# A change to a kernel

A Trainium2 kernel in raw Bass. Each change is traced through the code before it is run; then its result is given, and at the end why.

## The inputs

From the reference program:

~~~python
D_MODEL = 1024
BATCH = 1
SEQ = 256
DEPTH = 2
GRID_W = 64
CTX_LEN = 256
HEAD_DIM = 64
A_HEADS = 8
A_KV_HEADS = 2
A_WINDOW = 128
A_BLOCK = 128
B_HEADS = 8
NA_ROWS = 8
NA_COLS = 16
QA_W = A_HEADS * HEAD_DIM
KVA_W = A_KV_HEADS * HEAD_DIM
QKVB_W = B_HEADS * HEAD_DIM
EVEN_SPLITS = (QA_W, QA_W + KVA_W, QA_W + 2 * KVA_W, QA_W + 2 * KVA_W + QKVB_W, QA_W + 2 * KVA_W + 2 * QKVB_W)
EVEN_IN = QA_W + 2 * KVA_W + 3 * QKVB_W
EVEN_OUT = (A_HEADS + B_HEADS) * HEAD_DIM
C_HEADS = 16
C_Q_RANK = 384
C_KV_RANK = 256
C_NOPE = 64
C_ROPE = 32
C_V = 64
C_IN = C_Q_RANK + C_KV_RANK + C_ROPE
C_OUT = C_HEADS * C_V
Q_BLOCK = 128
D_FF = 4 * D_MODEL
N_EVEN = (DEPTH + 1) // 2
N_ODD = DEPTH // 2
ROPE_THETA = 10000.0
NORM_EPS = 1e-6
NEG_INF = -1e30
DEPTH_2 = 1
EPS = 1e-6
DN_HEADS = 4
DN_DK = 128
DN_DV = 128
DN_KEY = DN_HEADS * DN_DK
DN_VAL = DN_HEADS * DN_DV
DN_CONV = 3
CHUNK = 64
SC_WIDTH = 512
SC_CONV = 3
FN_GROUPS = 4
FN_GROUP_DIM = 128
N_BRANCH = 3
def setup_inputs(seed=0):
    out = dict(first_inputs(seed))
    for name, value in second_inputs(seed + 1).items():
        if name != "x":
            out[name + "_2"] = value
    return out
def setup_inputs(seed=0):
    import zlib
    import numpy as np
    out = dict(_drawn_inputs(seed))
    spreads = {}
    factors = {'norm_mix': 6.616,
     'a_q_norm': 8.0,
     'a_k_norm': 8.0,
     'a_sink': 8.0,
     'b_q_norm': 8.0,
     'b_k_norm': 8.0,
     'b_rpb': 8.0,
     'o_qa_norm': 8.0,
     'o_kva_norm': 6.375,
     'o_qn_nope': 8.0,
     'o_qn_rope': 8.0,
     'o_kn_nope': 8.0,
     'o_kn_rope': 8.0,
     'ctx_2': 52.552,
     'c_ctx_2': 64.0,
     'b_mod_2': 4.518,
     'norm1_g_2': 8.0,
     'dn_a_log_2': 3.57,
     'dn_dt_bias_2': 2.796,
     'dn_onorm_g_2': 200.0,
     'b_gate_2': 22.071,
     'norm2_g_2': 64.0,
     'final_g_2': 28.005,
     'w_fn_out_2': 5.574}
    for name, (base, spread) in spreads.items():
        noise = np.random.default_rng([zlib.crc32(name.encode()), seed]).standard_normal(out[name].shape)
        drawn = base * np.exp(spread * noise) if base else spread * noise
        out[name] = jnp.asarray(drawn.astype(out[name].dtype))
    for name, factor in factors.items():
        out[name] = (out[name] * factor).astype(out[name].dtype)
    return out
~~~

## The kernel

This version passes the check below. Parts that the changes do not touch are left out, as marked.

~~~python
from contextlib import ExitStack
import numpy as np
import concourse.bass as bass
from concourse import mybir
F32 = mybir.dt.float32
F32R = mybir.dt.float32r
ALU = mybir.AluOpType
ACT = mybir.ActivationFunctionType
AX = mybir.AxisListType
P = 128
D = 1024
DC = D // P
# ... lines 13 to 18 left out
HD = 64
EVEN_HEADS = 16
MLA_HEADS = 16
MLA_QK = 96
# ... lines 23 to 25 left out
DN_HEADS = 4
# ... lines 27 to 46 left out
SHARED, N_SHARED = columns([("ident", P), ("ones", P), ("eps", 1), ("stack", 2)])
C0, N_C0 = columns([("pair", P), ("rot", P), ("cos", LAT), ("sin", LAT), ("window", 2 * LAT), ("near", 2 * LAT)])
# ... lines 49 to 52 left out
def rope_tables(dims):
# ... lines 54 to 57 left out
    cos, sin = np.zeros((dims, LAT)), np.zeros((dims, LAT))
    swap = np.zeros((dims, dims))
    for part, pos in enumerate((t // GRID, t % GRID)):
        ang = pos[None, :].astype(np.float32) * inv[:, None].astype(np.float32)
        for second in range(2):
            rows = part * half + second * quarter + np.arange(quarter)
            cos[rows], sin[rows] = np.cos(ang), np.sin(ang)
# ... lines 65 to 67 left out
    return cos, sin, swap
def const_arrays():
    i, j = np.arange(P)[:, None], np.arange(P)[None, :]
    shared = np.zeros((P, N_SHARED), np.float32)
    shared[:, SHARED["ident"]] = i == j
# ... lines 73 to 77 left out
    cos, sin, swap = rope_tables(HD)
    c0[:, C0["cos"]], c0[:, C0["sin"]] = np.tile(cos, (2, 1)), np.tile(sin, (2, 1))
    c0[:, C0["rot"]] = np.kron(np.eye(2), swap).T
# ... lines 81 to 92 left out
    cos, sin, swap = rope_tables(32)
    c1[:64, C1["cos96"]] = 1.0
    c1[64:96, C1["cos96"]], c1[64:96, C1["sin96"]] = cos, sin
    rot = np.zeros((P, MLA_QK))
    rot[64:96, 64:96] = swap.T
    c1[:, C1["rot96"]] = rot
# ... lines 99 to 108 left out
    tok = np.concatenate([np.cos(ang), np.sin(ang)], 1) / 16.0
    c2[:, C2["dft_tok"]] = tok.reshape(2, P, 2 * LAT).transpose(1, 0, 2).reshape(P, 4 * LAT)
    ang = 2 * np.pi * ((i * j) % P) / P
    c2[:, C2["dft_cos"]], c2[:, C2["dft_nsin"]] = np.cos(ang) / P ** 0.5, -np.sin(ang) / P ** 0.5
    return {"shared": shared, "c0": c0, "c1": c1, "c2": c2}
WEIGHTS = {
# ... lines 115 to 117 left out
    "odd_in": (D, 512, 1), "odd_in_b": (D, 160, 1), "uq": (Q_RANK, 768, 2), "ukv": (KV_RANK, 1024, 2),
# ... lines 119 to 124 left out
def build(nc, dram, out):
    with ExitStack() as ctx:
# ... lines 127 to 129 left out
        def sem(name):
            if name not in sems:
                sems[name] = ctx.enter_context(nc.semaphore(name))
            return sems[name]
        slab_at = -(-nc.sbuf_base // 32) * 32
        slab = sb("slab", DC * TOK + ARENA)
# ... lines 136 to 153 left out
        ident = shared[:, SHARED["ident"]]
# ... lines 155 to 183 left out
        prob = [take(TOK) for _ in range(4)]
        probT = [take(TOK) for _ in range(3)]
# ... lines 186 to 193 left out
        prob1 = [take(TOK) for _ in range(4)]
        probT1 = [take(TOK) for _ in range(3)]
# ... lines 196 to 225 left out
        kT = take(DN_HEADS, TOK)
        qT = take(DN_HEADS, LAT)
        vT = take(DN_HEADS, TOK)
# ... lines 229 to 237 left out
        beta, gl, G, tG, eG, eGL, eKD, nG, nbeG = (take(4, 8) for _ in range(9))
# ... lines 239 to 244 left out
        diagG, zA, zB, zC = slots(0, 2), slots(2, 2), slots(4, 2), work[:, 6 * 512:7 * 512]
# ... lines 246 to 249 left out
        Xb, VN, KD, BV, S = ([work[:, (2 * n + d) * 512:(2 * n + d + 1) * 512] for d in range(2)] for n in range(5))
# ... lines 251 to 263 left out
        def filled(eng, tag):
            b, _, n = groups[tag]
            eng.wait_ge(psum_filled[b], n + 1)
        def drained(eng, tag):
            b, n, _ = groups[tag]
            eng.wait_ge(psum_drained[b], n + 1)
# ... lines 270 to 307 left out
        ATT = {
            "even": dict(units=even_units(), scale=HD ** -0.5, prob=prob, probT=probT, width=TOK, lag=3),
# ... lines 310 to 316 left out
        def even_items():
            return [dict(tag=("even", i), rows=slice(0, P), w=TOK, mat=k0("pair"), scale=1.0,
                         outs=[(slice(0, P), par("gain_even")[:, i:i + 1], qk[:, i, :])]) for i in range(13)]
        def q_items():
            return [dict(tag=("uq", i), rows=slice(0, MLA_QK), w=LAT, mat=k1("mean96")[0:MLA_QK, :], scale=1.0,
# ... lines 322 to 327 left out
        def kr_items():
            return [dict(tag=("kr", 0), rows=slice(64, 96), w=TOK, mat=k1("mean96")[64:96, 64:96], scale=1.0,
                         outs=[(slice(64, 96), par("gain_kr")[64:96, :], krope[64:96, :])])]
        ITEMS = {"even": even_items(), "uq": q_items(), "uk": k_items(), "kr": kr_items()}
        ROPE = {
            "even": ([qk[:, c, 0:LAT] for c in (0, 1, 2, 3, 12)], slice(0, P), k0("rot"), k0("cos"), k0("sin"), rtmp,
                     [("even", c) for c in (0, 1, 2, 3, 12)]),
            "uq": ([q1[0:MLA_QK, i, :] for i in range(MLA_HEADS)], slice(0, MLA_QK), k1("rot96")[0:MLA_QK, :],
                   k1("cos96"), k1("sin96"), rtmp1, [("uq", i) for i in range(MLA_HEADS)]),
            "kr": ([krope[64:96, 0:LAT]], slice(64, 96), k1("rot96")[64:96, 64:96],
                   k1("cos96"), k1("sin96"), rtmp1, [("kr", 0)]),
# ... lines 339 to 344 left out
        def _(pe):
# ... lines 346 to 364 left out
            def take_block(name, blk):
# ... lines 366 to 368 left out
                rows, cols, _ = WEIGHTS[name]
# ... lines 370 to 391 left out
            def split_linear(name, blocks, hi, lo, width, tag, before=None):
                rows, cols, _ = WEIGHTS[name]
# ... lines 394 to 423 left out
            def ada_turn():
# ... lines 425 to 429 left out
                for mi in range(4):
# ... lines 431 to 434 left out
                    ins = nc.tensor.transpose(b[:, 2 * mi:2 * mi + 2], ada_row[0:2, 0, mi * P:(mi + 1) * P],
                                              ident[0:2, 0:2])
# ... lines 437 to 495 left out
            def rope(name, i):
                acts, rows, swap, _, _, _, src = ROPE[name]
                pe.wait_ge(sem(f"{name}_scaled"), src[i][1] + 1)
                t = (name, "rot", i)
                b = open_group(t)
                close(mm(b[rows, 0:LAT], swap, acts[i], start=True, stop=True), t)
            def attention(name):
# ... lines 503 to 505 left out
                for i in range(n + lag + 1):
                    if i < n:
# ... lines 508 to 511 left out
                        if u["bias"] is not None:
                            ins = mm(b[:, 0:LAT], ident, u["bias"], start=False, stop=True)
                        close(ins, t)
                    if name == "even" and i in ada_steps:
                        ada_part()
                    if lag <= i < n + lag:
# ... lines 518 to 522 left out
                        for kt in range(u["n"] // P):
                            ins = nc.tensor.transpose(b[:, kt * P:(kt + 1) * P],
                                                      a["prob"][j % 4][:, kt * P:(kt + 1) * P], ident)
# ... lines 526 to 537 left out
                    if name == "even" and i in ada_steps:
# ... lines 539 to 561 left out
            items = ITEMS["even"]
            for blk in range(3):
                w = take_block("even_in", blk)
                for mi in range(4):
                    i = blk * 4 + mi
                    product(("even", i), DC, lambda k: w[:, k, mi * P:(mi + 1) * P], lambda k: h[:, k, :],
                            before=h_ready("mix0") if i == 0 else None)
                    if mi == 3:
                        release_block(("even", i))
                    if i:
                        mean_of("even", i - 1)
            w = take_block("even_in_a", 0)
            product(("even", 12), DC, lambda k: w[:, k, 0:P], lambda k: h[:, k, :])
            mean_of("even", 11)
            for t in range(4):
                product(("va", t), DC, lambda k: h[:, k, t * P:(t + 1) * P], lambda k: w[:, k, P:2 * P], width=P)
                if t == 1:
                    mean_of("even", 12)
            release_block(("va", 3))
            w = take_block("even_in", 3)
            for t in range(4):
                product(("vb", t), DC, lambda k: h[:, k, t * P:(t + 1) * P], lambda k: w[:, k, :])
                rope("even", t)
            release_block(("vb", 3))
            rope("even", 4)
# ... lines 587 to 591 left out
            attention("even")
            linear("even_out", lambda k: h[:, k, :], TOK,
                   lambda k: drained(pe, ("even", "o", k)))
# ... lines 595 to 617 left out
            product(("kr", 0), DC, lambda k: w[:, k, P:P + 32], lambda k: h[:, k, :], rows=slice(64, 96))
            release_block(("kr", 0))
            mean_of("kr", 0)
            pe.wait_ge(sem("cq_scaled"), 3)
            for blk in range(2):
                w = take_block("uq", blk)
                for hi in range(8):
                    i = blk * 8 + hi
                    product(("uq", i), 3, lambda k: w[:, k, hi * MLA_QK:(hi + 1) * MLA_QK], lambda k: cq[:, k, :],
                            rows=slice(0, MLA_QK), width=LAT)
                    if hi == 7:
                        release_block(("uq", i))
                    if i:
                        mean_of("uq", i - 1)
                    if i >= 3:
                        rope("uq", i - 3)
            mean_of("uq", 15)
            rope("kr", 0)
            w = take_block("ukv", 0)
            pe.wait_ge(sem("ckv_scaled"), 2)
            for i in range(8):
                product(("uk", i), 2, lambda k: w[:, k, i * P:(i + 1) * P], lambda k: ckv[:, k, :])
                if i < 3:
                    rope("uq", 13 + i)
# ... lines 642 to 651 left out
            pe.wait_ge(sem("uq_roped"), MLA_HEADS)
# ... lines 653 to 670 left out
            def tokens_first(name, src, ready):
                for t in range(4):
                    pe.wait_ge(sem(ready), 4)
                    b = open_group((name, t))
                    for hd in range(DN_HEADS):
                        ins = nc.tensor.transpose(b[:, hd * P:(hd + 1) * P], src[:, hd, t * P:(t + 1) * P], ident)
# ... lines 677 to 702 left out
            for t in range(4):
                b = open_group(("G", t))
                mm(b[:, 0:4], k2("until0"), gl[:, t, 0:4], start=True, stop=True)
                mm(b[:, 4:8], k2("until1"), gl[:, t, 4:8], start=True, stop=True)
                close(mm(b[:, 8:16], ones, gl[:, t, :], start=True, stop=True), ("G", t))
# ... lines 708 to 717 left out
            def heads(tag, lhsT, rhs, which=None):
                b = open_group(tag, which)
                for hd in range(DN_HEADS):
                    ins = mm(b[:, hd * P:(hd + 1) * P], lhsT(hd), rhs(hd), start=True, stop=True)
                close(ins, tag)
            def hs(hd):
                return slice(hd * P, (hd + 1) * P)
            def level_products(n):
                li, t = divmod(n, 4)
                pe.wait_ge(sem("XR_ready"), n + 1)
                drained(pe, ("u", li, t))
                heads(("tt", li, t), lambda hd: XR[:, t, hs(hd)], lambda hd: ubuf[:, n % 2, hs(hd)])
                if li < len(LEVELS) - 1:
                    heads(("ti", li, t), lambda hd: ubuf[:, n % 2, hs(hd)], lambda hd: XR[:, t, hs(hd)])
            for n in range(8):
                t, d = divmod(n, 2)
                pe.wait_ge(sem("diag"), n + 1)
                b = open_group(("Gb", d, t))
                close(mm(b[:, :], ones, diagG[:, d, :], start=True, stop=True), ("Gb", d, t))
# ... lines 737 to 744 left out
            for li in range(len(LEVELS)):
                for t in range(4):
# ... lines 747 to 749 left out
                    heads(("u", li, t), lambda hd: lev[:, n % 3, hs(hd)], lambda hd: YR[:, n % 3, hs(hd)])
# ... lines 751 to 753 left out
            for s in range(4):
                for d in range(2):
                    t = SCAN[d][s]
                    n = 2 * s + d
                    if s:
                        drained(pe, ("S", d, s - 1))
                        heads(("ks", d, s), lambda hd: kT[:, hd, t * P:(t + 1) * P], lambda hd: S[d][:, hs(hd)])
                    if t < 2:
                        heads(("o1", d, s), lambda hd: qT[:, hd, t * P:(t + 1) * P], lambda hd: S[d][:, hs(hd)])
                    if s == 0:
                        pe.wait_ge(sem("TT_ready"), 8)
                for d in range(2):
# ... lines 766 to 768 left out
                    heads(("vn", d, s), lambda hd: TT[d][:, t, hs(hd)], lambda hd: Xb[d][:, hs(hd)])
                for d in range(2):
# ... lines 771 to 773 left out
                    if s < 3:
                        pe.wait_ge(sem("KD_ready"), n + 1)
                        heads(("S", d, s), lambda hd: KD[d][:, hs(hd)], lambda hd: VN[d][:, hs(hd)])
                    if t < 2:
                        heads(("o2", d, s), lambda hd: attnT[:, 2 * d + t, hs(hd)], lambda hd: VN[d][:, hs(hd)])
                if s < 3:
                    ada_step()
            for t in range(2):
                pe.wait_ge(sem("o_ready"), t + 1)
                b = open_group(("oT", t))
                for hd in range(DN_HEADS):
                    ins = nc.tensor.transpose(b[:, hs(hd)], otok[:, t, hs(hd)], ident)
# ... lines 786 to 812 left out
        def raw_part(q):
            n, at, size, _ = parts[q]
# ... lines 815 to 833 left out
        def _(sp):
            def load(dst, src, s):
                sp.dma_start(dst, src).then_inc(sem(s), 16)
            load(params[:, :], dram["params"], "consts_in")
            for n, (name, blk, tag) in enumerate(stream):
# ... lines 839 to 844 left out
                rows, cols, _ = WEIGHTS[name]
# ... lines 846 to 848 left out
        def _(act):
            A = nc.scalar.activation
            def load(dst, src, s):
                act.dma_start(dst, src).then_inc(sem(s), 16)
# ... lines 853 to 926 left out
            def mlp(name, width, func, end):
                ups = 0
                keep = HIDDEN_CHUNKS[name]
                total = sum(1 for s, _ in mlp_groups(name) if s == "up")
# ... lines 931 to 952 left out
            def attention(name):
# ... lines 954 to 956 left out
                for i in range(n + lag + 1):
                    if name == "even":
# ... lines 959 to 972 left out
                    if name == "even":
# ... lines 974 to 988 left out
            for i in range(13):
                item_square("even", i)
                if i:
                    item_root("even", i - 1)
            for t in range(4):
                copy_out(("va", t), v0[:, t, 512:640], P)
                if t == 1:
                    item_root("even", 12)
            for t in range(4):
                copy_out(("vb", t), v0[:, t, 0:512])
            attention("even")
# ... lines 1000 to 1019 left out
            item_square("kr", 0)
            drained(act, ("cq", 2))
            item_root("kr", 0)
            filled(act, ("kr", "mean", 0))
            for i in range(16):
                item_square("uq", i)
                if i == 1:
                    drained(act, ("kr", 0))
                    drained(act, ("ckv", 1))
                if i:
                    item_root("uq", i - 1)
            item_root("uq", 15)
            for i in range(8):
                if i == 0:
                    filled(act, ("uq", "mean", 15))
                item_square("uk", i)
                if i == 1:
                    drained(act, ("uq", 15))
# ... lines 1038 to 1069 left out
            for i in range(9):
                if i < 8:
                    src = kT[:, i, :] if i < 4 else qT[:, i - 4, :]
# ... lines 1073 to 1076 left out
                    A(sq[:, i % 2, 0:width], src, ACT.Square).then_inc(sem("l2_sq"), 1)
# ... lines 1078 to 1089 left out
            act.wait_ge(sem("G_parts"), 1)
            A(eG, G, ACT.Exp).then_inc(sem("G_exp"), 1)
# ... lines 1092 to 1100 left out
            for t in range(4):
                for d in range(2):
                    n = 2 * t + d
                    act.wait_ge(sem("zA"), n + 1)
                    for hd in range(DN_HEADS):
                        ins = A(zA[:, d, hd * P:(hd + 1) * P], zA[:, d, hd * P:(hd + 1) * P], ACT.Exp,
                                bias=G[:, t, 4 * d + hd:4 * d + hd + 1], scale=-1.0)
                    ins.then_inc(sem("decayA"), 1)
                    if t < 2:
                        act.wait_ge(sem("zB"), n + 1)
                        for hd in range(DN_HEADS):
# ... lines 1112 to 1118 left out
            for n in range(4 * len(LEVELS)):
                li, t = divmod(n, 4)
                if n >= 2:
                    pl, pt = divmod(n - 2, 4)
# ... lines 1123 to 1162 left out
        def _(dve):
            V = nc.vector
            count = [0]
            def link(ins):
                count[0] += 1
                ins.then_inc(sem("vector_chain"), 1)
                dve.wait_ge(sem("vector_chain"), count[0])
            ada = [0]
            def ada_turn():
# ... lines 1172 to 1176 left out
                V.tensor_tensor(mod[n][:, cols, :], bank(t)[:, 0:8].rearrange("p (m s) -> p m s", s=SIDES),
                                par(f"ada_b{n}").rearrange("p (m s) -> p m s", s=SIDES)[:, cols, :], ALU.add)\
                    .then_inc(free(t), 1)
            def ada_gains(n, at):
# ... lines 1181 to 1183 left out
                link(V.scalar_tensor_tensor(out=gains[n][:, 8 * at:8 * at + 8, :],
                                            in0=mod[n][:, 8 + 24 * at:16 + 24 * at, :], scalar=1.0,
                                            in1=g[:, 8 * at:8 * at + 8, :], op0=ALU.add, op1=ALU.mult))
            def norm(name, width, n, at):
                drained(dve, (name, "ss"))
                link(V.reciprocal(root[:, 0, 0:width], root[:, 0, 0:width]))
                for c in range(DC):
                    for s in range(width // LAT):
                        cols = slice(s * LAT, (s + 1) * LAT)
                        V.scalar_tensor_tensor(out=h[:, c, cols], in0=x[:, c, cols],
                                               scalar=gains[n][:, at + c, s:s + 1], in1=root[:, 0, cols],
                                               op0=ALU.mult, op1=ALU.mult).then_inc(sem(f"{name}_m"), 1)
            def residual(name, n, at, width):
                for c in range(DC):
                    t = (name, c)
                    filled(dve, t)
                    for s in range(width // LAT):
                        cols = slice(s * LAT, (s + 1) * LAT)
                        ins = V.scalar_tensor_tensor(out=x[:, c, cols], in0=bank(t)[:, cols],
                                                     scalar=mod[n][:, at + c, s:s + 1], in1=x[:, c, cols],
                                                     op0=ALU.mult, op1=ALU.add)
                    ins.then_inc(free(t), 1)
            def item_scale(name, i):
                it = ITEMS[name][i]
                drained(dve, (name, "mean", i))
                r = root[it["rows"], i % 2, 0:it["w"]]
                link(V.reciprocal(r, r))
                for n, (rows, gain, dst) in enumerate(it["outs"]):
                    ins = V.scalar_tensor_tensor(out=dst, in0=bank(it["tag"])[rows, 0:it["w"]], scalar=gain,
                                                 in1=root[rows, i % 2, 0:it["w"]], op0=ALU.mult, op1=ALU.mult)
                    ins.then_inc(sem(f"{name}_part"), 1)
                dve.wait_ge(sem(f"{name}_part"), (i + 1) * len(it["outs"]))
                V.engine_nop().then_inc(sem(f"{name}_scaled"), 1)
                V.engine_nop().then_inc(free(it["tag"]), 1)
            def rope(name, i):
# ... lines 1219 to 1231 stand in the diff
                sinks = [0]
                lag = a["lag"]
                for i in range(n + lag + 2):
                    if name == "even":
                        if i - 1 in ada_ends[1:]:
                            ada_turn()
                    if i < n:
                        u = units[i]
                        t = (name, "s", i)
                        filled(dve, t)
                        link(V.reduce_max(stat[:, 0, i:i + 1], bank(t)[:, 0:u["n"]], AX.X))
                        if u["sink"] is None:
                            ins = V.tensor_scalar(stat[:, 1, i:i + 1], stat[:, 0, i:i + 1], -a["scale"], None, ALU.mult)
                        else:
                            ins = V.tensor_scalar(stat[:, 1, i:i + 1], stat[:, 0, i:i + 1], -a["scale"],
                                                  nsink[:, u["sink"]:u["sink"] + 1], ALU.mult, ALU.min)
                        ins.then_inc(sem(f"{name}_nb"), 1)
                    if name == "even":
                        split_until(ada_parts_by(i, 1))
                    if 1 <= i < n + 1:
                        j = i - 1
                        u = units[j]
                        drained(dve, (name, "s", j))
                        if u["sink"] is not None:
                            sinks[0] += 1
                            dve.wait_ge(sem("sink_exp"), sinks[0])
                            link(V.tensor_tensor(stat[:, 2, j:j + 1], stat[:, 2, j:j + 1], stat[:, 3, j:j + 1], ALU.add))
                        link(V.reciprocal(stat[:, 2, j:j + 1], stat[:, 2, j:j + 1]))
                        pr = a["prob"][j % 4][:, 0:u["n"]]
                        V.tensor_scalar(pr, pr, stat[:, 2, j:j + 1], None, ALU.mult).then_inc(sem(f"{name}_p"), 1)
                    if name == "even":
                        split_until(ada_parts_by(i, 2))
                    if i >= lag + 2 and units[i - lag - 2]["last"]:
                        c = units[i - lag - 2]["c"]
                        dve.wait_ge(sem(f"{name}_pv"), i - lag - 1)
# ... lines 1267 to 1277 left out
            def split_norm(name, width, n, at):
# ... lines 1279 to 1281 left out
                for c in range(DC + 1):
# ... lines 1283 to 1290 left out
                    if c:
                        for s in range(sides):
                            cols = slice(s * LAT, (s + 1) * LAT)
                            dve.wait_ge(sem(f"{name}_hi"), (c - 1) * sides + s + 1)
                            ins = V.scalar_tensor_tensor(out=h_lo[:, c - 1, cols], in0=sq[:, (c - 1) % 2, cols],
                                                         scalar=mod[n][:, at + c - 1, s:s + 1],
                                                         in1=h_hi[:, c - 1, cols].bitcast(F32),
                                                         op0=ALU.add, op1=ALU.subtract)
# ... lines 1299 to 1301 left out
            def mlp(name, width, end, n):
                total = sum(1 for s, _ in mlp_groups(name) if s == "up")
# ... lines 1304 to 1309 left out
                for step, i in mlp_groups(name):
                    if step == "up":
# ... lines 1312 to 1321 left out
                        V.engine_nop().then_inc(sem(f"{name}_full"), 1)
# ... lines 1323 to 1326 left out
                    else:
# ... lines 1328 to 1330 left out
                        for s in range(width // LAT):
                            cols = slice(s * LAT, (s + 1) * LAT)
                            ins = V.scalar_tensor_tensor(out=x[:, i % 8, cols], in0=bank(t)[:, cols],
                                                         scalar=mod[n][:, 40 + i % 8, s:s + 1], in1=x[:, i % 8, cols],
                                                         op0=ALU.mult, op1=ALU.add)
# ... lines 1336 to 1343 left out
            for _ in range(ADA_START):
                ada_turn()
            ada_gains(0, 0)
            dve.wait_ge(sem("x_in"), 32)
            norm("mix0", TOK, 0, 0)
            dve.wait_ge(sem("near_in"), 16)
            link(V.tensor_scalar(nsink, par("sink"), -1.0, None, ALU.mult))
            for hd in range(8):
                ins = V.scalar_tensor_tensor(out=near[:, hd, :], in0=near[:, hd, :], scalar=HD ** 0.5,
                                             in1=k0("near"), op0=ALU.mult, op1=ALU.add)
            link(ins)
            V.engine_nop().then_inc(sem("near_ready"), 1)
            for i in range(13):
                item_scale("even", i)
            for i in range(5):
                rope("even", i)
            attention("even")
            residual("even_out", 0, 16, TOK)
            ada_turn()
            ada_gains(0, 1)
            split_until(split[0] + PARTS - 1)
            split_norm("mlp0", TOK, 0, 24)
            mlp("mlp0", TOK, parts_before("mlp_down0"), 0)
            ada_turn()
            ada_gains(1, 0)
            dve.wait_ge(sem("c1_in"), 16)
            norm("mix1", TOK, 1, 0)
            for at, (name, n, width, dst) in enumerate((("cq", 3, LAT, cq), ("ckv", 2, TOK, ckv))):
                drained(dve, (name, "ss"))
                link(V.reciprocal(root[:, at, 0:width], root[:, at, 0:width]))
                for i in range(n):
                    t = (name, i)
                    link(V.scalar_tensor_tensor(out=dst[:, i, :], in0=bank(t)[:, 0:width],
                                                scalar=par(f"gain_{name}")[:, i:i + 1], in1=root[:, at, 0:width],
                                                op0=ALU.mult, op1=ALU.mult))
                    V.engine_nop().then_inc(free(t), 1)
                    V.engine_nop().then_inc(sem(f"{name}_scaled"), 1)
            item_scale("kr", 0)
            for i in range(16):
                item_scale("uq", i)
                if i >= 3:
                    rope("uq", i - 3)
            rope("kr", 0)
            for i in range(8):
                if i < 3:
                    rope("uq", 13 + i)
                item_scale("uk", i)
            c1_done = None
            attention("odd")
            residual("odd_out", 1, 16, LAT)
            ada_turn()
            ada_gains(1, 1)
            split_until(split[0] + PARTS - 1)
            split_norm("mlp1", LAT, 1, 24)
            mlp("mlp1", LAT, parts_before("mlp_down1"), 1)
            ada_turn()
            ada_gains(2, 0)
            dve.wait_ge(sem("c2_in"), 16)
            dve.wait_ge(sem("ctx2_in"), 16)
            norm("mix2", TOK, 2, 0)
            for t in range(4):
                filled(dve, ("ba", t))
                V.tensor_copy(gsum[:, t, :], bank(("ba", t))[:, 0:16]).then_inc(free(("ba", t)), 1)
                drained(dve, ("ba", t))
                link(V.tensor_tensor(dtmp[:, 0, t, :], gsum[:, t, 8:16], par("dt_bias"), ALU.add))
            link(V.tensor_scalar(dtmp[:, 2], dtmp[:, 0], -1.0, None, ALU.mult))
            link(V.tensor_tensor(dtmp[:, 1], dtmp[:, 0], dtmp[:, 2], ALU.max))
            V.tensor_scalar(dtmp[:, 0], dtmp[:, 0], 0.0, None, ALU.max).then_inc(sem("ba_dt"), 1)
            dve.wait_ge(sem("ba_dt"), 1)
            dve.wait_ge(sem("gate_parts"), 3)
            link(V.tensor_tensor(dtmp[:, 0], dtmp[:, 0], dtmp[:, 2], ALU.add))
            for t in range(4):
                link(V.scalar_tensor_tensor(out=gl[:, t, :], in0=dtmp[:, 0, t, :], scalar=-1.0,
                                            in1=decay[:, 0:8], op0=ALU.mult, op1=ALU.mult))
            V.engine_nop().then_inc(sem("g_ready"), 1)
            def conv3(dst, src, taps, width, first):
                link(first(dst[:, 0:width], src[:, 0:width], taps[:, 1:2]))
                for tap, d0, s0 in ((0, 1, 0), (2, 0, 1)):
                    o = dst[:, 0:LAT].rearrange("p (r c) -> p r c", c=GRID)[:, :, d0:d0 + GRID - 1]
                    i = src[:, 0:LAT].rearrange("p (r c) -> p r c", c=GRID)[:, :, s0:s0 + GRID - 1]
                    ins = V.scalar_tensor_tensor(out=o, in0=i, scalar=taps[:, tap:tap + 1], in1=o,
                                                 op0=ALU.mult, op1=ALU.add)
                    if width == TOK:
                        o = dst[:, LAT + d0:TOK - 1 + d0]
                        i = src[:, LAT + s0:TOK - 1 + s0]
                        link(ins)
                        ins = V.scalar_tensor_tensor(out=o, in0=i, scalar=taps[:, tap:tap + 1], in1=o,
                                                     op0=ALU.mult, op1=ALU.add)
# ... lines 1432 to 1435 left out
            for i in range(12):
# ... lines 1437 to 1443 left out
                V.engine_nop().then_inc(sem("conv"), 1)
                V.engine_nop().then_inc(free(t), 1)
            sc_taps = par("conv_sc").rearrange("p (c t) -> p c t", t=3)
            def short_conv(i):
                filled(dve, ("sx", i))
                drained(dve, ("scc", i))
                V.tensor_tensor(sc_tmp[:, 0, :], bank(("sx", i))[:, 0:LAT], scx[:, i, :], ALU.mult)\
                    .then_inc(free(("sx", i)), 1)
                drained(dve, ("sx", i))
                conv3(sc_tmp[:, 1, :], sc_tmp[:, 0, :], sc_taps[:, i, :], LAT, scaled)
                link(V.tensor_copy(scx[:, i, :], sc_tmp[:, 1, :]))
            def short_gate(i):
                drained(dve, ("sb", i))
                link(V.tensor_tensor(scx[:, i, :], scx[:, i, :], scb[:, i, :], ALU.mult))
                V.engine_nop().then_inc(sem("sc_ready"), 1)
            for i in range(8):
                name = "k" if i < 4 else "q"
                width = TOK if i < 4 else LAT
                drained(dve, ("l2", i))
                link(V.reciprocal(root[:, i % 2, 0:width], root[:, i % 2, 0:width]))
                a = kT[:, i, :] if i < 4 else qT[:, i - 4, :]
                V.scalar_tensor_tensor(out=a, in0=a, scalar=1.0 if i < 4 else P ** -0.5, in1=root[:, i % 2, 0:width],
                                       op0=ALU.mult, op1=ALU.mult).then_inc(sem(f"{name}_unit"), 1)
            for t in range(4):
                filled(dve, ("G", t))
                V.tensor_copy(gsum[:, t, :], bank(("G", t))[:, 0:16]).then_inc(free(("G", t)), 1)
                drained(dve, ("G", t))
            V.tensor_copy(G, gsum[:, :, 0:8])
            link(V.tensor_copy(tG, gsum[:, :, 8:16]))
            link(V.tensor_scalar(nG, G, -1.0, None, ALU.mult))
            link(V.tensor_tensor(dtmp[:, 0], tG, G, ALU.subtract))
            V.engine_nop().then_inc(sem("G_parts"), 1)
            dve.wait_ge(sem("G_exp"), 3)
            dve.wait_ge(sem("gate_parts"), 3)
            link(V.tensor_tensor(nbeG, beta, eG, ALU.mult))
            link(V.tensor_scalar(nbeG, nbeG, -1.0, None, ALU.mult))
            def hs(hd):
                return slice(hd * P, (hd + 1) * P)
            def by_head(a):
# ... lines 1483 to 1496 stand in the diff
                filled(dve, tg)
                link(V.tensor_tensor(by_head(zA[:, d, :]), by_head(bank(tg)[:, :]), spread(k2(f"off{d}")), ALU.add))
                V.engine_nop().then_inc(sem("zA"), 1)
                if t < 2:
                    link(V.tensor_tensor(by_head(zB[:, d, :]), by_head(bank(tg)[:, :]), spread(k2(f"offT{d}")),
                                         ALU.subtract))
                    V.engine_nop().then_inc(sem("zB"), 1)
                V.engine_nop().then_inc(free(tg), 1)
            def decayed(n):
                t, d = divmod(n, 2)
                tk, tq = ("kk", t), ("qk", t)
                filled(dve, tk)
                dve.wait_ge(sem("decayA"), n + 1)
                dst = Amat[:, t, :] if d == 0 else zC
                for hd in range(DN_HEADS):
                    ins = V.scalar_tensor_tensor(out=dst[:, hs(hd)], in0=bank(tk)[:, hs(hd)],
                                                 scalar=beta[:, t, 4 * d + hd:4 * d + hd + 1], in1=zA[:, d, hs(hd)],
                                                 op0=ALU.mult, op1=ALU.mult)
                link(ins)
                if d:
                    V.engine_nop().then_inc(free(tk), 1)
                    V.tensor_tensor(Amat[:, t, :], Amat[:, t, :], zC, ALU.add).then_inc(sem("A_ready"), 1)
                    dve.wait_ge(sem("A_ready"), t + 1)
                if t < 2:
                    filled(dve, tq)
                    dve.wait_ge(sem("decayB"), n + 1)
# ... lines 1523 to 1538 stand in the diff
                filled(dve, ("tt", li, t))
                V.tensor_tensor(Y[:, t, :], Y[:, t, :], bank(("tt", li, t))[:, :], ALU.subtract)\
                    .then_inc(free(("tt", li, t)), 1)
                if li < len(LEVELS) - 1:
                    filled(dve, ("ti", li, t))
                    dve.wait_ge(sem("XR_ready"), n + 1)
                    V.tensor_tensor(X[:, t, :], X[:, t, :], bank(("ti", li, t))[:, :], ALU.subtract)\
                        .then_inc(free(("ti", li, t)), 1)
            dve.wait_ge(sem("inv_start"), 4)
            for n in range(4 * len(LEVELS)):
                li, t = divmod(n, 4)
                if n >= 3:
                    filled(dve, ("u", *divmod(n - 3, 4)))
                if li:
                    drained(dve, ("tt", li - 1, t))
                V.tensor_tensor(by_head(YR[:, n % 3, :]), by_head(Y[:, t, :]),
                                spread(k2("within")[:, li * P:(li + 1) * P]), ALU.mult).then_inc(sem("YR_ready"), 1)
                if n >= 3:
                    take_off(n - 3)
            for n in range(4 * len(LEVELS) - 3, 4 * len(LEVELS)):
                take_off(n)
            dve.wait_ge(sem("lev_ready"), 4 * len(LEVELS))
            dve.wait_ge(sem("XR_ready"), 4 * len(LEVELS))
            for t in range(4):
                drained(dve, ("tt", len(LEVELS) - 1, t))
                for d in range(2):
                    V.tensor_tensor(by_head(TT[d][:, t, :]), by_head(Y[:, t, :]), spread(k2(f"until{d}")), ALU.mult)\
                        .then_inc(sem("TT_ready"), 1)
            for s in range(4):
                for d in range(2):
                    t = SCAN[d][s]
                    def col(a, hd):
                        return a[:, t, 4 * d + hd:4 * d + hd + 1]
                    if s:
                        filled(dve, ("vn", d, s - 1))
                        filled(dve, ("S", d, s - 1))
# ... lines 1575 to 1577 left out
                    for hd in range(DN_HEADS):
                        ins = V.tensor_scalar(dst[:, hs(hd)], vtok[t][:, hd // 2, (hd % 2) * P:(hd % 2 + 1) * P],
                                              col(beta, hd), None, ALU.mult)
                    link(ins)
                    if s == 0:
                        V.engine_nop().then_inc(sem("X_ready"), 1)
                    if s < 3:
                        for hd in range(DN_HEADS):
                            ins = V.tensor_scalar(KD[d][:, hs(hd)], ktok[:, t, hs(hd)], col(eKD, hd), None, ALU.mult)
                        link(ins)
                        V.engine_nop().then_inc(sem("KD_ready"), 1)
                if s:
                    for d in range(2):
                        t = SCAN[d][s]
                        filled(dve, ("ks", d, s))
                        for hd in range(DN_HEADS):
                            ins = V.scalar_tensor_tensor(out=Xb[d][:, hs(hd)], in0=bank(("ks", d, s))[:, hs(hd)],
                                                         scalar=col(nbeG, hd), in1=BV[d][:, hs(hd)],
                                                         op0=ALU.mult, op1=ALU.add)
                        link(ins)
                        V.engine_nop().then_inc(free(("ks", d, s)), 1)
                        V.engine_nop().then_inc(sem("X_ready"), 1)
                for d in range(2):
                    t = SCAN[d][s]
                    if t < 2:
                        filled(dve, ("o1", d, s))
                        for hd in range(DN_HEADS):
                            ins = V.scalar_tensor_tensor(out=otok[:, t, hs(hd)], in0=bank(("o1", d, s))[:, hs(hd)],
                                                         scalar=col(eG, hd), in1=otok[:, t, hs(hd)],
                                                         op0=ALU.mult, op1=ALU.add)
                        link(ins)
                        V.engine_nop().then_inc(free(("o1", d, s)), 1)
                for d in range(2):
                    t = SCAN[d][s]
                    if s < 3:
                        filled(dve, ("S", d, s))
                        for hd in range(DN_HEADS):
                            if s == 0:
                                ins = V.tensor_copy(S[d][:, hs(hd)], bank(("S", d, s))[:, hs(hd)])
                            else:
                                ins = V.scalar_tensor_tensor(out=S[d][:, hs(hd)], in0=S[d][:, hs(hd)],
                                                             scalar=col(eGL, hd), in1=bank(("S", d, s))[:, hs(hd)],
                                                             op0=ALU.mult, op1=ALU.add)
                        link(ins)
                        V.engine_nop().then_inc(free(("S", d, s)), 1)
                    if t < 2:
                        filled(dve, ("o2", d, s))
                        link(V.tensor_tensor(otok[:, t, :], otok[:, t, :], bank(("o2", d, s))[:, :], ALU.add))
                        V.engine_nop().then_inc(free(("o2", d, s)), 1)
                if s < 3:
                    ada_turn()
            V.engine_nop().then_inc(sem("o_ready"), 1)
            V.engine_nop().then_inc(sem("o_ready"), 1)
            for t in range(2):
                filled(dve, ("oT", t))
                V.tensor_copy(onT[:, :, t * P:(t + 1) * P], by_head(bank(("oT", t))[:, :])).then_inc(free(("oT", t)), 1)
            for i in range(4):
                drained(dve, ("on", i))
                r = root[:, i % 2, 0:LAT]
                link(V.reciprocal(r, r))
                link(V.tensor_tensor(r, r, zs[:, i, :], ALU.mult))
                V.scalar_tensor_tensor(out=onT[:, i, :], in0=onT[:, i, :], scalar=par("onorm"), in1=r,
                                       op0=ALU.mult, op1=ALU.mult).then_inc(sem("on_ready"), 1)
            for at, name in ((8, "sc_out"), (16, "fn_out"), (0, "dn_out")):
                for c in range(DC):
                    t = (name, c)
                    filled(dve, t)
                    drained(dve, ("gate", at + c))
                    V.tensor_tensor(gates[:, at + c, :], gates[:, at + c, :], bank(t)[:, 0:LAT], ALU.mult)\
                        .then_inc(free(t), 1)
                    if name == "dn_out":
                        drained(dve, t)
                        drained(dve, ("fn_out", c))
                        drained(dve, ("sc_out", c))
                        link(V.tensor_tensor(merged[:, c, :], gates[:, c, :], gates[:, 8 + c, :], ALU.add))
                        V.tensor_tensor(merged[:, c, :], merged[:, c, :], gates[:, 16 + c, :], ALU.add)\
                            .then_inc(sem("merged_ready"), 1)
            residual("o2", 2, 16, LAT)
            ada_gains(2, 1)
            split_until(split[0] + PARTS - 1)
            split_norm("ffn", LAT, 2, 24)
            ada_turn()
            mlp("ffn", LAT, parts_before("ffn_out"), 2)
            drained(dve, ("final", "ss"))
            link(V.reciprocal(root[:, 0, 0:LAT], root[:, 0, 0:LAT]))
            for c in range(DC):
                V.scalar_tensor_tensor(out=h[:, c, 0:LAT], in0=x[:, c, 0:LAT], scalar=par("final_g")[:, c:c + 1],
# ... lines 1665 to 1670 stand in the diff
            drained(pool, ("vt", 3))
            for t in range(4):
                for hd in range(DN_HEADS):
                    nc.gpsimd.tensor_copy(X[:, t, hd * P:(hd + 1) * P], ident)
                    ins = nc.gpsimd.tensor_copy(Y[:, t, hd * P:(hd + 1) * P], ident)
                ins.then_inc(sem("inv_start"), 1)
            pool.wait_ge(sem("inv_start"), 4)
            def by_head(a):
# ... lines 1679 to 1684 stand in the diff
                if n >= 3:
                    filled(pool, ("u", *divmod(n - 3, 4)))
                nc.gpsimd.tensor_tensor(by_head(lev[:, n % 3, :]), by_head(Amat[:, t, :]), spread("between", li), ALU.mult)\
                    .then_inc(sem("lev_ready"), 1)
            drained(pool, ("f2", 3))
            pool.wait_ge(sem("sc_ready"), 1)
            level_part(0)
            for n in range(4 * len(LEVELS)):
                li, t = divmod(n, 4)
                if n < 4 * len(LEVELS) - 1:
                    level_part(n + 1)
                if li == 0:
                    pool.wait_ge(sem("A_ready"), 4)
                else:
                    drained(pool, ("ti", li - 1, t))
                nc.gpsimd.tensor_tensor(by_head(XR[:, t, :]), by_head(X[:, t, :]), spread("within", li), ALU.mult)\
                    .then_inc(sem("XR_ready"), 1)
def kernel(**inputs):
    import concourse.bacc as bacc
    from concourse.bass_utils import run_bass_kernel_spmd
    a = {k: np.ascontiguousarray(np.asarray(v)) for k, v in inputs.items()}
    def feature_major(t):
        return t.T.reshape(-1, P, t.shape[0]).transpose(1, 0, 2)
    def column(v):
        return v.reshape(-1, P).T
    def rows(v):
        return np.broadcast_to(v.reshape(1, -1), (P, v.size))
    def twice(v):
        return np.repeat(column(v), 2, axis=1)
    def pack(w, cols):
        k, n = w.shape
        return w.reshape(k // P, P, n // cols, cols).transpose(2, 1, 0, 3).reshape(n // cols, P, -1)
    def pack_split(w, cols):
        k, n = w.shape
        return w.reshape(k // P, P, n // cols, cols // P, P).transpose(2, 1, 3, 0, 4).reshape(n // cols, P, -1)
# ... lines 1720 to 1724 left out
    w = {
# ... lines 1726 to 1731 left out
        "uq": pack(a["o_w_uq"][0], 768),
# ... lines 1733 to 1782 left out
~~~

## The check

Each version is built for the chip and then run in the instruction-level simulator with its race detector on. The run must end, and the outputs must be finite and agree with the reference within bounds. A version can fail by a data race, a semaphore race, a deadlock, NaN or inf, wrong values, a read of memory that it has not written, or a refusal by the build. The simulator fills memory that was never written with NaN and refuses most reads of bytes that still belong to an earlier tile.

## Change 1, to the kernel above

~~~diff
--- before.py
+++ after.py
@@ -1219,13 +1219,10 @@
                 acts, rows, _, cos, sin, tmp, src = ROPE[name]
                 t = (name, "rot", i)
                 filled(dve, t)
+                if i >= 2:
+                    dve.wait_ge(sem(f"{name}_roped"), i - 1)
                 V.tensor_tensor(tmp[rows, i % 2, :], bank(t)[rows, 0:LAT], sin[rows, :], ALU.mult)\
                     .then_inc(free(t), 1)
-                dve.wait_ge(sem(f"{name}_scaled"), src[i][1] + 1)
-                link(V.tensor_tensor(acts[i], acts[i], cos[rows, :], ALU.mult))
-                drained(dve, t)
-                V.tensor_tensor(acts[i], acts[i], tmp[rows, i % 2, :], ALU.add).then_inc(sem(f"{name}_roped"), 1)
-                dve.wait_ge(sem(f"{name}_roped"), i + 1)
             def attention(name):
                 a = ATT[name]
                 units, n = a["units"], len(a["units"])
@@ -1483,14 +1480,6 @@
                 return a.rearrange("p (h c) -> p h c", c=P)
             def spread(m):
                 return m.unsqueeze(1).to_broadcast([P, DN_HEADS, P])
-            def diagonal(n):
-                t, d = divmod(n, 2)
-                if t:
-                    filled(dve, ("Gb", d, t - 1))
-                for hd in range(DN_HEADS):
-                    ins = V.tensor_scalar(diagG[:, d, hs(hd)], ident, G[:, t, 4 * d + hd:4 * d + hd + 1], None, ALU.mult)
-                link(ins)
-                V.engine_nop().then_inc(sem("diag"), 1)
             def masked_sums(n):
                 t, d = divmod(n, 2)
                 tg = ("Gb", d, t)
@@ -1523,16 +1512,12 @@
                     link(V.tensor_tensor(attnT[:, 2 * d + t, :], bank(tq)[:, :], zB[:, d, :], ALU.mult))
                     if d:
                         V.engine_nop().then_inc(free(tq), 1)
-            diagonal(0)
             for n in range(9):
-                if n < 7:
-                    diagonal(n + 1)
                 if n < 8:
                     masked_sums(n)
                 if n:
                     decayed(n - 1)
-                if n < 8:
-                    (short_conv if n < 4 else short_gate)(n % 4)
+                    (short_conv if n < 5 else short_gate)((n - 1) % 4)
             link(V.memset(otok[:, :, :], 0.0))
             def take_off(n):
                 li, t = divmod(n, 4)
@@ -1665,6 +1650,23 @@
                                        in1=root[:, 0, 0:LAT], op0=ALU.mult, op1=ALU.mult).then_inc(sem("result"), 1)
         @block.gpsimd
         def _(pool):
+            def rope(name, i):
+                acts, rows, _, cos, _, tmp, src = ROPE[name]
+                t = (name, "rot", i)
+                filled(pool, t)
+                pool.wait_ge(sem(f"{name}_scaled"), src[i][1] + 1)
+                nc.gpsimd.tensor_tensor(acts[i], acts[i], cos[rows, :], ALU.mult).then_inc(sem(f"{name}_cos"), 1)
+                pool.wait_ge(sem(f"{name}_cos"), i + 1)
+                drained(pool, t)
+                nc.gpsimd.tensor_tensor(acts[i], acts[i], tmp[rows, i % 2, :], ALU.add)\
+                    .then_inc(sem(f"{name}_roped"), 1)
+            for i in range(5):
+                rope("even", i)
+            for i in range(13):
+                rope("uq", i)
+            rope("kr", 0)
+            for i in range(13, 16):
+                rope("uq", i)
             pool.wait_ge(sem("kr_roped"), 1)
             for hd in range(MLA_HEADS):
                 nc.gpsimd.tensor_copy(k1h[64:96, hd, :], krope[64:96, :]).then_inc(sem("kr_copied"), 1)
@@ -1679,6 +1681,14 @@
                 return a.rearrange("p (h c) -> p h c", c=P)
             def spread(name, li):
                 return k2(name)[:, li * P:(li + 1) * P].unsqueeze(1).to_broadcast([P, DN_HEADS, P])
+            pool.wait_ge(sem("G_parts"), 1)
+            for n in range(8):
+                t, d = divmod(n, 2)
+                if t:
+                    filled(pool, ("Gb", d, t - 1))
+                nc.gpsimd.tensor_tensor(by_head(diagG[:, d, :]), ident.unsqueeze(1).to_broadcast([P, DN_HEADS, P]),
+                                        G[:, t, 4 * d:4 * d + 4].unsqueeze(2).to_broadcast([P, DN_HEADS, P]),
+                                        ALU.mult).then_inc(sem("diag"), 1)
             def level_part(n):
                 li, t = divmod(n, 4)
                 pool.wait_ge(sem("A_ready"), t + 1)
~~~

### Trace

1. The hunks, in order.
- DVE `rope`: keeps only the sine product into `tmp[rows, i % 2, :]`, adds a wait on `{name}_roped >= i - 1` for `i >= 2`, and drops the cosine product, the sum and the closing wait.
- DVE `diagonal(n)` is removed (`diagG`, `diag`).
- The DVE mask loop drops the `diagonal` calls and moves `short_conv`/`short_gate` one trip later.
- Pool gains `rope` (new semaphore `{name}_cos`, and it now raises `{name}_roped`), called for even 0..4, uq 0..12, kr 0, uq 13..15.
- Pool gains eight products writing `diagG[:, d, :]`, raising `diag`.

2. DVE and Pool on the even set. DVE writes `rtmp` slot `i % 2`; Pool reads it after `drained(pool, t)`, which the DVE product's `.then_inc(free(t), 1)` meets.
- i=0 writes slot 0 and i=1 writes slot 1, with no wait.
- i=2 reuses slot 0 and waits `even_roped >= 1`, so Pool's rope 0 has finished.
- i=4 waits `>= 3`, so rope 2 has finished.
The slot rule is right inside one name.

3. The activation operand. PE reads `acts[i]` in the rot matmul, and Pool overwrites it only after `filled(pool, t)`. The scaled value comes from DVE, and Pool waits `{name}_scaled >= src[i][1] + 1`. The Pool sum follows the Pool product through `pool.wait_ge(sem(f"{name}_cos"), i + 1)`. That wait matters, since the Trainium skill's GPSIMD page does not count consecutive Pool instructions as a barrier between cores. Each Pool operand is SBUF; the PSUM operand stays on DVE, so the rule that GpSimd has no PSUM access is kept. The cosine table shares its constant block with `rot`, which PE reads before `filled` can hold; PE's wait for that load is among lines left out.

4. Now the uq and kr sets together. `ROPE["uq"]` and `ROPE["kr"]` both name `rtmp1`. uq uses rows `slice(0, MLA_QK)`, that is 0..95; kr uses rows 64..95 with i=0, hence slot 0. DVE order is `item_scale("uq", i)` then `rope("uq", i - 3)` up to i=15, which gives uq 12, and then `rope("kr", 0)`.
- uq 10 waits `uq_roped >= 9` and writes slot 0.
- uq 11 waits `>= 10` and writes slot 1.
- uq 12 waits `>= 11` and writes `rtmp1[0:96, 0, :]`.
- kr 0 skips the wait because `i >= 2` is false, and writes `rtmp1[64:96, 0, :]`.

5. Is Pool's read for uq 12 ordered before that kr write? Pool's uq 12 does the cosine product, waits on `uq_cos >= 13`, waits drained, then adds from `tmp[rows, 0, :]` and raises `uq_roped` to 13. DVE's only wait between its uq 12 and kr products is `filled(dve, ("kr", "rot", 0))`. PE raises it after `mean_of("uq", 15)` and the `kr_scaled` wait. `kr_scaled` was raised by `item_scale("kr", 0)` before the uq loop, so it carries nothing of Pool's uq ropes.

6. Could PE carry Pool progress by another road? PE waits `uq_roped` only at `pe.wait_ge(sem("uq_roped"), MLA_HEADS)`, after the `ukv` loop. The bank's earlier groups are drained by DVE or ACT; the uq rot banks are freed by DVE's sine product, not by Pool's add. The last Pool fact DVE holds is `uq_roped >= 11`, which covers ropes 0..10. Nothing printed orders Pool's read for uq 12 before the DVE write to rows 64..95 of slot 0. The body of `open_group` is left out, but its visible use is bank reuse. In the earlier code DVE did the add itself and then waited `uq_roped >= i + 1`, which protected this sharing.

7. The next reuse. DVE uq 13 waits `uq_roped >= 12` and writes slot 1, safe against uq 11. DVE uq 14 waits `>= 13` and writes slot 0 rows 0..95. Pool's kr comes after its uq 12, and 13 does not include `kr_roped`. So Pool's kr read of slot 0 rows 64..95 is also unordered with the uq 14 write. uq 15 waits `>= 14`, covering uq 13 in slot 1, and Pool reaches uq 13 after issuing kr.

8. Can the new waits hang? DVE uq 12 needs Pool through rope 10, whose sine product DVE has issued. DVE uq 14 needs Pool's uq 12, then Pool's kr needs DVE's kr, which is earlier in DVE order. Pool's call order 0..12, kr, 13..15 matches both PE and DVE. No cycle appears.

9. The diagonal products. Pool waits `G_parts >= 1`, raised by DVE after `G` is written.
- n=0 and n=1 write slots d=0 and d=1 for t=0.
- n=2 waits `filled(pool, ("Gb", 0, 0))`, so PE has read slot 0.
- n=7 waits for Gb(1, 2).
PE waits `diag >= n + 1` with one increment per trip, eight in all. The shapes are [P, 4, P] on all three sides and `4 * d` picks the same columns as before. Pool no longer inherits DVE's `G_exp` and `gate_parts` waits; whether `work` had ACT users until then lies in lines left out.

10. The shifted short work. Trips n=1..4 give `short_conv(0..3)` and n=5..8 give `short_gate(0..3)`, the same eight calls in the same order. `zA[:, d]` is rewritten by `masked_sums(n)` after `decayed(n - 2)`, as the trip order gives. Pool waits `sc_ready >= 1` only after its diagonal products, which depend on PE reads and not on lev, so no cycle forms.

11. Forecast. The faults are the two in `rtmp1` slot 0. The one met first is the DVE kr write against Pool's uq 12 read, and the uq 14 write against Pool's kr read follows. Both are missing orders on every schedule, even where timing would leave the values right, so the race detector is expected to report them before any output is compared.

Verdict before the run: it fails with a data race (chance of passing: 4 in 100).

### Result

The version failed with a data race.

~~~text
RaceCondition: Single-core race (core 0)
WRITE(slab) without proper synchronization with prior op WRITE(slab) which is DVE instruction #919, but this WRITE is only synchronized with DVE instructions through #916.
Prior Instruction I-15690 : DVE TensorTensor wait:S[uq_roped]>=11 out=[dt.float32@slab_set+26368:[[28396, 96], [1, 256]]] in=[dt.float32@bank1_set:[[512, 96], [1, 256]], dt.float32@consts_set+2368:[[3840, 96], [1, 256]]] op=AluOpType.mult  update:S[psum_drained1]++1
Current Instruction I-15692 : DVE TensorTensor wait:S[psum_filled3]>=60 out=[dt.float32@slab_set+1843712:[[28396, 32], [1, 256]]] in=[dt.float32@bank3_set+32768:[[512, 32], [1, 256]], dt.float32@consts_set+248128:[[3840, 32], [1, 256]]] op=AluOpType.mult  update:S[psum_drained3]++1
~~~

## Trying a fix

Step 5 found it. I-15692 is the kr product, I-15690 (#919) uq 12's; the report pairs both writes of `rtmp1` slot 0, ordered only through #916. `uq_roped >= 13` before kr orders Pool's read and that write; `kr_roped >= 1` before uq 14 mends step 7's reuse.

~~~diff
--- before.py
+++ after.py
@@ -1381,7 +1381,10 @@
                 if i >= 3:
                     rope("uq", i - 3)
+            dve.wait_ge(sem("uq_roped"), 13)
             rope("kr", 0)
             for i in range(8):
                 if i < 3:
+                    if i == 1:
+                        dve.wait_ge(sem("kr_roped"), 1)
                     rope("uq", 13 + i)
                 item_scale("uk", i)
~~~

Pool raises `uq_roped` to 13 after uq 12's drained product, and `kr_roped` to 1 after kr's, so each reuse of slot 0 follows both the earlier write and its read. Both waits need only products DVE issued earlier, so neither should deadlock. The remaining risk is later: Pool's earlier `diagG` writes may meet users of `work` in left-out lines, and the shifted short calls may meet PE's bank order. These look likely sound. Chance of passing: 80 in 100.

The patched version failed with a data race.

~~~text
RaceCondition: Serialization hazard (Pool instruction with Q7 core 4 reading SBUF partitions 64-79 then Pool instruction with Q7 core 0 reading SBUF partitions 64-79): the earlier instruction is Pool instruction #41 and engine Pool is only synchronized with Pool instructions through #40 when the current instruction issues; two Q7 cores both reading, or both writing, the same 16 SBUF partitions at the same time can corrupt data and hang the Pool engine (seen on trn2 hardware). Make the Pool engine wait for the earlier instruction's completion before it issues the current one.
Earlier instruction:
I-18234 :  PL TensorTensor wait:S[psum_drained1]>=60 out=[dt.float32@slab_set+7168:[[28396, 96], [1, 256]]] in=[dt.float32@slab_set+7168:[[28396, 96], [1, 256]], dt.float32@slab_set+26368:[[28396, 96], [1, 256]]] op=AluOpType.add  update:S[uq_roped]++1
Current instruction:
[cut]
~~~

### A second try, on top of the first

The first race is gone; a second, which it hid, now shows. The message is cut after the current instruction's label. I-18234 is likely Pool's uq 12 add: it covers 96 partitions, reads offset 26368, where uq 12's product wrote, and waits on bank 1, which that product freed. Counted from operand start 0, core 4 reads partitions 64-79. Next is kr's cosine product, starting at 64, where core 0 reads 64-79. The new Pool call `rope("kr", 0)` starts at 64 after uq calls that start at 0; its waits before the cosine product do not cover #41. Pool needs `uq_roped >= 13` there. The same slip follows twice: uq 13 starts at 0 right after kr's add, and the `k1h[64:96]` copies start at 64 after uq 15's add. `kr_roped >= 1` and `uq_roped >= 16` close those.

~~~diff
--- before.py
+++ after.py
@@ -1668,8 +1668,10 @@
             for i in range(13):
                 rope("uq", i)
+            pool.wait_ge(sem("uq_roped"), 13)
             rope("kr", 0)
+            pool.wait_ge(sem("kr_roped"), 1)
             for i in range(13, 16):
                 rope("uq", i)
-            pool.wait_ge(sem("kr_roped"), 1)
+            pool.wait_ge(sem("uq_roped"), 16)
             for hd in range(MLA_HEADS):
                 nc.gpsimd.tensor_copy(k1h[64:96, hd, :], krope[64:96, :]).then_inc(sem("kr_copied"), 1)
~~~

Every change of start partition among the ropes and the copies now follows a wait on Pool's last add. The counts 13, 1 and 16 are reached by adds already issued when each wait comes, so no deadlock arises. The copies still follow `kr_roped >= 1`. The `diagG` products start at 0 like their neighbours. What remains is a possible hidden fault in left-out users of `work` or in PE's order around the shifted short calls. Chance of passing: 80 in 100.

The patched version passed the check.

The run confirms that both races are gone in the simulator; this version was not run on a chip. The patch cures them. It gives up some overlap: DVE waits for Pool before kr and uq 14, and Pool waits at three hand-overs. The hand-overs before uq 13 and the `k1h` copies were not tested alone. The first forecast missed the core hazard; its fears about `work` and PE's order were guesses at left-out lines.

## Why change 1 failed

The rule, which the first message shows for DVE, is that a second write of the same bytes by DVE needs a wait or an explicit drain even on one engine. The removed `drained(dve, t)` and closing `dve.wait_ge(sem(f"{name}_roped"), i + 1)` gave it.

The second fault has its own rule. A Pool instruction deals partitions to its Q7 cores from the operand's start partition, so a change of start can hand the same 16 partitions to another core. Where both cores read, or both write, those partitions, a completion wait or an explicit drain must stand between the two instructions. Before the change the ropes ran on DVE, and Pool's copies into `k1h[64:96]` had none of them in front.

A chip can be harmed. The in-order Vector queue may keep the two writes apart, but Pool's unfinished read of slot 0 for uq 12 has no order against the kr write, and the engines run independently. No run shows whether bytes would be lost. The hazard of two Q7 cores on the same partitions is real on trn2.

The trace in hindsight. Steps 4 to 6 decided the first fault.

Step 11 is false in "The one met first is the DVE kr write against Pool's uq 12 read": the reported pair is the two DVE writes. The trace never examined write against write, though the same missing wait causes both.

Step 11 is also false in "The faults are the two in `rtmp1` slot 0". Moving ropes with starts 0 and 64 to Pool brought the Q7 core hazard. Step 3 named the cores but looked only inside one rope. There its reason for the `{name}_cos` wait does not hold: the product and the sum start at the same partition, so no core reads what another core wrote. Step 7 passed over the hand-over from kr to uq 13.

The fault of step 7, uq 14 against Pool's kr read, was real by the code; no run reported it. The patched version closes it with the `kr_roped` wait. Step 3 on the constants load, step 6 on `open_group` and step 9 on `work` rested on left-out lines; the passing run found no fault there, in the simulator only.

To carry over. When half of a read-modify step moves to another engine and a per-name slot guard replaces a full wait, check every name that shares the scratch buffer, at each switch between names, for both the other engine's read and the same engine's earlier write. Where the new engine is Pool, check for a completion wait as well at each change of start partition that lets two cores read, or write, the same partitions.
